# A change to a kernel

A Trainium2 kernel in Tile. Each change is traced through the code before it is run; then its result is given, and at the end why.

## The inputs

From the reference program:

~~~python
D_MODEL = 1024
BATCH = 1
SEQ = 512
DEPTH = 2
CTX_LEN = 256
GRID_W = 64
EPS = 1e-6
NEG_INF = -1e30
GLA_HEADS = 6
GLA_DK = 32
GLA_DV = 64
GLA_LOWRANK = 16
GLA_TAU = 16.0
GLA_CHUNK = 16
ROPE_BASE = 10000.0
SC_WIDTH = 256
SC_GROUPS = 4
NA_HEADS = 6
NA_DH = 64
NA_WIN_ROWS = 8
NA_WIN_COLS = 16
FFN_DIM = 2816
GLA_QK = GLA_HEADS * GLA_DK
GLA_V = GLA_HEADS * GLA_DV
NA_W = NA_HEADS * NA_DH
MIX_WIDTH = GLA_V + SC_WIDTH + NA_W
IN_SPLIT = (GLA_QK, GLA_QK, GLA_V, GLA_LOWRANK, GLA_LOWRANK, GLA_V,
            SC_WIDTH, SC_WIDTH, SC_WIDTH, NA_W, NA_W, NA_W)
IN_WIDTH = 2 * GLA_QK + 2 * GLA_V + 2 * GLA_LOWRANK + 3 * SC_WIDTH + 3 * NA_W
DEPTH_2 = 1
HEAD_DIM = 64
Q_BLOCK = 128
A_HEADS = 4
A_PATTERNS = ((128, 1), (512, 4), (2048, 16))
A_GROUPS = 3
A_WIDTH = A_HEADS * HEAD_DIM
B_HEADS = 4
B_WIDTH = B_HEADS * HEAD_DIM
IDX_HEADS = 4
IDX_DIM = 64
TOPK_MAX = 256
C_HEADS = 4
C_WIDTH = C_HEADS * HEAD_DIM
C_LORA_W = 32
C_LORA_A = 32
C_LORA_G = 64
C_LORA_V = 16
def setup_inputs(seed=0):
    out = dict(first_inputs(seed))
    for name, value in second_inputs(seed + 1).items():
        if name != "x":
            out[name + "_2"] = value
    return out
def setup_inputs(seed=0):
    import zlib
    import numpy as np
    out = dict(_drawn_inputs(seed))
    spreads = {}
    factors = {'gla_bg_fw': 8.0,
     'gla_bg_bw': 8.0,
     'gla_norm_g': 2.813,
     'sc_conv_b': 3.597,
     'na_rpb': 51.031,
     'ffn_conv_b': 2.854}
    for name, (base, spread) in spreads.items():
        noise = np.random.default_rng([zlib.crc32(name.encode()), seed]).standard_normal(out[name].shape)
        drawn = base * np.exp(spread * noise) if base else spread * noise
        out[name] = jnp.asarray(drawn.astype(out[name].dtype))
    for name, factor in factors.items():
        out[name] = (out[name] * factor).astype(out[name].dtype)
    return out
~~~

## The kernel

This version passes the check below. Parts that the changes do not touch are left out, as marked.

~~~python
import math
from contextlib import ExitStack
import numpy as np
import concourse.bacc as bacc
import concourse.bass as bass
import concourse.tile as tile
from concourse import bass_utils
from concourse import mybir
class Weave:
    HOP = 0.12
    def __init__(s, limits):
        s.tasks, s.lim = [], dict(limits)
        s.use = {r: 0 for r in limits}
        s.free = {e: 0.0 for e in "PAVGD"}
# ... lines 15 to 90 left out
        s.time = max(s.free.values())
cP, cA, cV, cG, cD, cN = (lambda c, e=e: (e, c) for e in "PAVGDN")
FT = mybir.dt.float32
FR = mybir.dt.float32r
# ... lines 95 to 116 left out
class K:
    def __init__(self, tc, ap, st):
        self.tc, self.nc, self.ap, self.st = tc, tc.nc, ap, st
        self.tab, self.since = None, []
    def pool(self, name, bufs=1, psum=False):
        if psum:
            return self.st.enter_context(self.tc.tile_pool(name=name, bufs=bufs, space=PSUM))
        return self.st.enter_context(self.tc.tile_pool(name=name, bufs=bufs))
# ... lines 125 to 129 left out
        return self.bp.tile(list(shape), FT, tag="g2", name="g2", bufs=NG2)
    def hl(self, i):
        return tuple(Tokens(x[:, i], c[:, i]) for x, c in zip(self.x2, self.hc))
# ... lines 133 to 168 left out
        (eng_lo or nc.vector).tensor_tensor(lo, x, hi.bitcast(FT), op=OP.subtract)
# ... lines 170 to 203 left out
    tiles = lambda *qs: [4 * q + i for i in range(4) for q in qs]
# ... lines 205 to 229 left out
def split_raw(k, raw, pool, tags, bufs):
    nc = k.nc
    n = raw.shape[1]
    hi, lo = (pool.tile([128, WN if pool is k.wpool else n], FR, tag=t, name=t, bufs=bufs)[:, :n] for t in tags)
# ... lines 234 to 236 left out
    nc.vector.tensor_tensor(lo, raw, hi.bitcast(FT), op=OP.subtract)
# ... lines 238 to 246 left out
def ada_piece(k, l, j):
    nc = k.nc
    both = None
    for h in range(2):
        src = k.ap["w_ada"][j, h]
        yield "+", "b", 1
        raw = [k.b3()[:, :512] for _ in range(2)]
# ... lines 254 to 324 left out
def norm_stats(k, x, sl, rs, after):
    nc = k.nc
    N = sl.stop - sl.start
    acc = [k.b3()[:, :N] for _ in range(2)]
# ... lines 329 to 339 left out
        ps = k.ps("at", [128, NL])[:, :n]
# ... lines 341 to 378 left out
class Gla:
# ... lines 380 to 448 left out
    def states(g):
        k, nc, V = g.k, g.k.nc, g.V
        W = (256, 256, 128)
        st = [[k.b3() for _ in range((6 * W[i]) // NT)] for i in range(3)]
# ... lines 453 to 577 left out
            tp = k.ps("at", [128, n, 128])
# ... lines 579 to 588 left out
        o = k.ps("at", [128, 128])
# ... lines 590 to 606 left out
        st = k.lpool.tile([128, 4, 2], FT, tag="nast", name="nast", bufs=4)
# ... lines 608 to 610 left out
            S[h] = k.ps("at", [128, 512])
# ... lines 612 to 640 left out
        S = k.ps("at", [128, 2, 256])
        for h in range(2):
            nc.tensor.matmul(S[:, h], qx[:, h], s.kk[p][:, CTX], start=True, stop=True)
        st = k.lpool.tile([128, 4, 2], FT, tag="nast", name="nast", bufs=4)
# ... lines 645 to 680 left out
        ps.append(k.ps("at", [128, NCX])[:M])
# ... lines 682 to 686 left out
        st, sp = i == 0, i == n - 1
# ... lines 688 to 695 left out
def dense_turns(k, src, kcs, xs, turns, M=128):
# ... lines 697 to 700 left out
    all_ = [p for t in turns for p in t[0]]
# ... lines 702 to 708 left out
        ps[1] = k.ps("at", [128, NCX])[:M]
    for j, (parts, waits, before, evac) in enumerate(turns):
# ... lines 711 to 721 left out
        if j == len(turns) - 1:
# ... lines 723 to 728 left out
def layer(k, w, l, x, xt, src):
# ... lines 730 to 791 left out
    def blk(j, ctx, evac, M=128):
        first = l == 0 and len(last) < 2
        if len(hn) > 1 and not last:
            turns = [([u], [t], None, evac if u[0] else None) for u, t in zip(full, hn)]
            t = w.add(dense_turns, k, k.ap["w_in_t"][l, j], range(8), h, turns, M, after=xt0[:7], bg=1)
# ... lines 797 to 801 left out
    g.Vt, a.Vt = ([k.b3() for _ in range(3)] for _ in range(2))
    om = [k.b3() for _ in range(8)]
# ... lines 804 to 893 left out
        tw.append(w.add(g.weights, c, after=gr + tc[n - 2:n - 1] * (n > 1), res=("g",)))
# ... lines 895 to 947 left out
    x = [k.b3() for _ in range(8)]
# ... lines 949 to 955 left out
    def closing(src, kcs, xs, q, waits, after, rate, first=None):
        done = [[None] * 8 for _ in units]
# ... lines 958 to 968 left out
        for m in range(8):
# ... lines 970 to 972 left out
            else:
                ev = plus(m, q, units[0])
                turns = [(units[0], [waits], None, marked(m, ev)), (units[1], (), last[7], plus(m, q, units[1]))]
                done[1][m] = w.add(lead, m, dense_turns(k, src(m), kcs, xs, turns), after=after(m), bg=1)
# ... lines 977 to 987 left out
    ys = [[None, None] for _ in range(22)]
# ... lines 989 to 997 left out
    def act(j):
# ... lines 999 to 1003 left out
        uh, ul = k.b3(FR), k.b3(FR)
# ... lines 1005 to 1010 left out
    for t, (j0, j1) in enumerate(((0, 8), (8, 15), (15, 22))):
        for j in range(j0, j1):
            pair = []
            for ab in range(2):
                dense_args = k, k.ap["ffn_up"][l, j, ab], range(8), h2
                if j == 0:
                    ev = [up(j, ab, u) for u in units] if upd else [None, up(j, ab)]
                    pair.append(w.add(dense_turns, *dense_args, [(u, [t], None, e) for u, t, e in zip(units, hn2, ev)], after=xw[:-1], bg=1))
                else:
                    pair.append(w.add(dense, *dense_args, upd, up(j, ab), 128, hn2, after=xw[:-1], bg=1))
                more(0.5)
            ut[j] = w.add(act, j, after=pair)
# ... lines 1023 to 1065 left out
def t2(k, shape=(128, 512), dt=FT):
    return k.b3p.tile(list(shape), dt, tag="t2", name="t2", bufs=k.NT2)
def t1(k, shape=(128, 256), dt=FT):
    return k.b2p.tile(list(shape), dt, tag="t1", name="t1", bufs=k.NT1)
def dense2(k, j, evac, halves=False):
# ... lines 1071 to 1074 left out
    for ts in (slice(0, 256), slice(256, 512)) if halves else (T4,):
        for kc in range(8):
            yield cP(0.32 if halves else 0.64)
            k.mm3([(ps[:, ts], ts)], tuple(t[:, kc:kc + 1] for t in w), [kc], k.x2, kc == 0, kc == 7)
# ... lines 1079 to 1081 left out
def values2(k, name, j, kcs, n, store):
    nc = k.nc
    xh, xl = k.x2
# ... lines 1085 to 1100 left out
class StageC:
# ... lines 1102 to 1126 left out
        ps = k.ps("at", [128, 512])
        nc.tensor.matmul(ps, k.c["lora"][:, i, p * 128:(p + 1) * 128], s.sm[6], start=True, stop=True)
        return ps
    def prepare(s, p):
# ... lines 1131 to 1162 left out
        ss = k.ps("at", [128, 512])
# ... lines 1164 to 1200 left out
        AX = [t2(k) for _ in range(4)]
# ... lines 1202 to 1222 left out
        bs = k.ps("at", [128, 512])
# ... lines 1224 to 1246 left out
        ps = k.ps("at", [128, 4, 128])
# ... lines 1248 to 1256 left out
        tp = k.ps("at", [128, 2, 128])
# ... lines 1258 to 1267 left out
            xp = k.ps("at", [128, 2, 128])
# ... lines 1269 to 1276 left out
            dp = k.ps("at", [128, 2, 2, 128])
# ... lines 1278 to 1296 left out
        tp = k.ps("at", [128, 4, 128])
# ... lines 1298 to 1308 left out
        ps = k.ps("at", [128, 4, 128])
# ... lines 1310 to 1316 left out
        mv = k.ps("at", [128, 2, 64])
# ... lines 1318 to 1330 left out
        ta = k.ps("at", [128, 2, 128])
# ... lines 1332 to 1339 left out
        ra = k.ps("at", [128, 4, 128])
# ... lines 1341 to 1371 left out
    def scan(s, p):
        k, nc, o = s.k, s.k.nc, s.o[p]
        St = [k.b2p.tile([128, 128], FT, tag="St", name="St", bufs=4) for _ in range(2)]
# ... lines 1375 to 1383 left out
                y = k.ps("at", [128, 2, 128])
# ... lines 1385 to 1407 left out
        mu = k.ps("at", [128, 512])
# ... lines 1409 to 1417 left out
        va = k.ps("at", [128, 512])
# ... lines 1419 to 1429 left out
def stage_vb(k):
    nc = k.nc
    k.vb = [t1(k) for _ in range(4)]
# ... lines 1433 to 1437 left out
class StageD:
    def __init__(s, k):
# ... lines 1440 to 1442 left out
        s.c = [{} for _ in range(4)]
# ... lines 1444 to 1467 left out
    def steps(s):
# ... lines 1469 to 1500 left out
        s.yo = [t2(k) for _ in range(2)]
# ... lines 1502 to 1623 left out
def padded(k, dst, n, order=False):
    nc = k.nc
    def evac(ps):
        dst[n] = [t2(k) for _ in range(2)]
# ... lines 1628 to 1644 left out
class StageA:
# ... lines 1646 to 1649 left out
    def values(s, g):
        k, nc = s.k, s.k.nc
        v = s.v[g] = [t1(k) for _ in range(4)]
# ... lines 1653 to 1659 left out
        s.v[g] = [t1(k) for _ in range(4)]
# ... lines 1661 to 1671 left out
        S1 = k.ps("at", [128, 2, 2, 128])
# ... lines 1673 to 1675 left out
            S0[h] = k.ps("at", [128, 512])
# ... lines 1677 to 1679 left out
        st = k.b2p.tile([128, 8, 2], FT, tag="st", name="st", bufs=6)
# ... lines 1681 to 1706 left out
        tp1 = k.ps("at", [128, 4, 128])
# ... lines 1708 to 1710 left out
            tp = k.ps("at", [128, 4, 128])
# ... lines 1712 to 1734 left out
class StageB:
# ... lines 1736 to 1739 left out
    def index(s, i):
# ... lines 1741 to 1763 left out
        for _ in range(16):
# ... lines 1765 to 1780 left out
        st = k.b2p.tile([128, 8, 2], FT, tag="st", name="st", bufs=6)
# ... lines 1782 to 1817 left out
class Merge:
# ... lines 1819 to 1828 left out
    def split(s):
        k = s.k
        s.x = [], []
        for i in range(2):
            h, l = t2(k, dt=FR), t2(k, dt=FR)
# ... lines 1834 to 1878 left out
class OutProj:
    def __init__(s, k, acc, x2d):
# ... lines 1881 to 1883 left out
        k.x1 = [[None] * 2 for _ in range(4)]
        s.st = [None] * 4
    def split(s, m):
        k, nc = s.k, s.k.nc
        h, l = (t[:, m] for t in k.x2)
# ... lines 1889 to 1892 left out
    def weights(s, h, q):
        k, nc = s.k, s.k.nc
        raw, = yield from load_raw(k, [k.ap["w2_out"][h, q]], 1024)
        for a in range(2):
            r = raw[:, a * 512:(a + 1) * 512]
            hi, lo = t2(k, dt=FR), t2(k, dt=FR)
# ... lines 1899 to 1909 left out
    def product(s, t, h):
        k, nc = s.k, s.k.nc
        mh, ml = k.x2
        ts = slice(t * 128, (t + 1) * 128)
        yield "+", "at", 1
        ps = k.ps("at", [128, 512])
# ... lines 1916 to 1931 left out
        st = s.st[t]
# ... lines 1933 to 1949 left out
            tp = k.ps("at", [128, 2, 128])
# ... lines 1951 to 1964 left out
    def add(s, w, parts, after):
        k, nc = s.k, s.k.nc
        def ln():
            yield cN(3.0)
            s.g, s.b = ([t1(k) for _ in range(4)] for _ in range(2))
# ... lines 1970 to 2009 left out
    V.tensor_tensor(le, bc(io[:, None, 128:160], 4, 32), bc(gs[:, :, None], 4, 32), op=OP.not_equal)
    V.scalar_tensor_tensor(le, le, -1e30, lg[:, :, 4:36], op0=OP.mult, op1=OP.add)
    m8 = R("m8r", 4, 8)
    ix = R("ix", 4, 8, dt=mybir.dt.uint32)
    for t in range(4):
        V.max(m8[:, t], le[:, t])
    for t in range(4):
        V.max_index(ix[:, t], m8[:, t], le[:, t])
    e = R("ex", 4, 2)
    V.tensor_copy(e, ix[:, :, 0:2])
    oh, one = R("oh", 4, 2, 32), R("oh2", 4, 32)
    V.tensor_tensor(oh, bc(io[:, None, None, 0:32], 4, 2, 32), bc(e[:, :, :, None], 4, 2, 32), op=OP.is_equal)
    V.tensor_tensor(one, oh[:, :, 0], oh[:, :, 1], op=OP.add)
    rp = k.ps("at", [128, 5, 32])
    flat = lambda x: x.rearrange("p a b -> p (a b)")
    nc.tensor.matmul(flat(rp[:, 0:4]), k.c["trist"], flat(one), start=True, stop=False)
    V.tensor_copy(pre[:, 1], one[:, 0])
    for t in range(1, 4):
        V.tensor_tensor(pre[:, t + 1], pre[:, t], one[:, t], op=OP.add)
    nc.tensor.matmul(flat(rp[:, 0:4]), k.c["ones"], flat(pre[:, 0:4]), start=False, stop=True)
    nc.tensor.matmul(rp[:, 4], k.c["ones"], pre[:, 4], start=True, stop=True)
    nx, suf = R("nx", 32), R("suf", 32)
    tmp, tm2, rj, xj, q, blk = R("tmp", 4, 2, 32), R("tm2", 4, 2, 32), R("rj", 4, 2), R("xj", 4, 2), R("q", 4, 2), R("blk", 4, 2)
    V.tensor_tensor(tmp, oh, bc(rp[:, 0:4, None, :], 4, 2, 32), op=OP.mult)
    V.tensor_reduce(rj, tmp, axis=AX.X, op=OP.add)
    V.tensor_scalar(q, rj, 1.0 / 64, -31.5 / 64, op0=OP.mult, op1=OP.add)
    V.tensor_scalar(q, q, MAGIC, -MAGIC, op0=OP.add, op1=OP.add)
    V.scalar_tensor_tensor(rj, q, -64.0, rj, op0=OP.mult, op1=OP.add)
    k.row = R("row", 4, 2)
    V.tensor_scalar(k.row, rj, 1.0, None, op0=OP.add)
    k.blk0, k.blk = R("blk0", 4, 2), blk
    V.scalar_tensor_tensor(k.blk0, q, 64.0, e, op0=OP.mult, op1=OP.add)
    ei = R("ei", 49)
    yield
    k.order(k.rows_made, V.tensor_scalar(nx, rp[:, 4], 1.0 / 64, -32.5 / 64, op0=OP.mult, op1=OP.add).ins)
    V.tensor_scalar(nx, nx, -0.25, MAGIC, op0=OP.max, op1=OP.add)
    V.tensor_scalar(nx, nx, -MAGIC, None, op0=OP.add)
    f = R("f", 4)
    V.tensor_reduce(f[:, 0:1], nx[:, EARLY:32], axis=AX.X, op=OP.max)
    V.scalar_tensor_tensor(nx[:, SWAP:SWAP + 1], f[:, 0:1], 0.0, nx[:, SWAP:SWAP + 1], op0=OP.is_equal, op1=OP.add)
    V.tensor_tensor_scan(suf[:, ::-1], k.c["ones"][:, 0:32], nx[:, ::-1], 0.0, op0=OP.mult, op1=OP.add)
    for i in (0, 8):
        cm = R("cm", 8, 32)
        V.tensor_tensor(cm, bc(suf[:, None, :], 8, 32), bc(io[:, i:i + 8, None], 8, 32), op=OP.is_gt)
        V.tensor_reduce(ei[:, i:i + 8], cm, axis=AX.X, op=OP.add)
    V.tensor_scalar(ei[:, 0:16], ei[:, 0:16], 1.0, 0.0, op0=OP.subtract, op1=OP.max)
    V.tensor_scalar(ei[:, 16:17], suf[:, 0:1], 1.0, None, op0=OP.subtract)
    V.tensor_scalar(f[:, 1:2], ei[:, 0:1], float(SWAP), None, op0=OP.subtract)
    V.tensor_scalar(f[:, 2:3], f[:, 1:2], -1.0, None, op0=OP.mult)
    V.tensor_scalar(ei[:, 17:49], io[:, 0:32], ei[:, 0:1], f[:, 2:3], op0=OP.is_equal, op1=OP.mult)
    V.tensor_tensor(ei[:, 17:49], ei[:, 17:49], io[:, 0:32], op=OP.add)
    V.tensor_copy(ei[:, 17 + SWAP:18 + SWAP], ei[:, 0:1])
    k.eid = R("eid", 49, dt=I32)
    V.tensor_copy(k.eid, ei)
    V.tensor_tensor(nx, suf, nx, op=OP.subtract)
    V.tensor_tensor(tm2, oh, bc(nx[:, None, None, :], 4, 2, 32), op=OP.mult)
    V.tensor_reduce(xj, tm2, axis=AX.X, op=OP.add)
    pl, p2 = R("pl", 4, 2), R("p2", 4, 2)
    V.tensor_scalar(pl, e, ei[:, 0:1], f[:, 2:3], op0=OP.is_equal, op1=OP.mult)
    V.tensor_scalar(p2, e, float(SWAP), f[:, 1:2], op0=OP.is_equal, op1=OP.mult)
    V.tensor_tensor(pl, pl, p2, op=OP.add)
    V.tensor_tensor(pl, pl, e, op=OP.add)
    V.tensor_tensor(xj, xj, q, op=OP.add)
    V.scalar_tensor_tensor(xj, xj, 31.0, pl, op0=OP.add, op1=OP.subtract)
    V.scalar_tensor_tensor(blk, q, 0.0, xj, op0=OP.is_gt, op1=OP.mult)
    V.tensor_tensor(blk, blk, pl, op=OP.add)
    sl = R("sl", 4, 2)
    V.scalar_tensor_tensor(sl, blk, 64.0, rj, op0=OP.mult, op1=OP.add)
    k.slot = R("slot", 4, 2, dt=I32)
    V.tensor_copy(k.slot, sl)
    gate, d = R("gate", 4, 2), R("dd", 4, 2)
    k.gate = gate
    V.tensor_reduce(gm, gt, axis=AX.X, op=OP.add)
    V.reciprocal(gm, gm)
    V.tensor_tensor(d[:, :, 0:1], m8[:, :, 1:2], m8[:, :, 0:1], op=OP.subtract)
    k.act(d[:, :, 0:1], d[:, :, 0:1], AF.Exp)
    V.tensor_scalar(d[:, :, 1:2], d[:, :, 0:1], 1.0, None, op0=OP.add)
    V.reciprocal(d[:, :, 1:2], d[:, :, 1:2])
    V.tensor_tensor(gate[:, :, 0:1], d[:, :, 1:2], gm[:, :, None], op=OP.mult)
    V.tensor_tensor(gate[:, :, 1:2], gate[:, :, 0:1], d[:, :, 0:1], op=OP.mult)
# ... lines 2090 to 2099 stand in the diff
        w = big(k)
        load = lambda w=w, j=j: k.nc.sync.dma_start(w, src(j, slice(0, 2048)))
        for c in range(4):
            out[4 * j + c] = w[:, c * 512:c * 512 + 512]
        loads.append(load) if j in late else load()
    return loads
PARTS = (0, 2, 1, 3, 4, 5)
def rows(k, blks, blk):
    nc, n = k.nc, len(blks)
    z = k.c2.tile([128, 3, 8], FT, tag="z", name="z", bufs=2)
    oh = [t1(k, [128, 4 // n, n, 64]) for _ in range(n)]
    for i, b in enumerate(blks):
        nc.vector.scalar_tensor_tensor(z[:, 0], blk.rearrange("p a b -> p (a b)"), b, k.row.rearrange("p a b -> p (a b)"), op0=OP.is_equal, op1=OP.mult)
        zz = z[:, 1 + i, 0:4]
        nc.vector.tensor_tensor(zz, z[:, 0, 0::2], z[:, 0, 1::2], op=OP.add)
        for j, o in enumerate(oh):
            m = 4 // n
            k.rows_made = nc.vector.tensor_tensor(o[:, :, i], k.c["iotas"][:, None, 1:65].to_broadcast([128, m, 64]),
                                                  zz[:, j * m:j * m + m, None].to_broadcast([128, m, 64]), op=OP.is_equal).ins
    out = []
    def part(i, after=None):
        h, i0 = i // 2, i % 2 * 2
        ps = k.ps("gl", [128, 2, 64 * n])
        for c in range(2):
            cs = slice((i0 + c) * 128, (i0 + c + 1) * 128)
            for t in range(4):
                mm = nc.tensor.matmul(ps[:, c], k.x1[t][h][:, cs], oh[t * n // 4][:, t % (4 // n)].rearrange("p a b -> p (a b)"),
                                      start=(t == 0), stop=(t == 3)).ins
                if after and c + t == 0:
                    k.order(after, mm)
        out.append(t1(k, [128, 2, 64 * n]))
        (nc.vector.tensor_copy if i % 2 else nc.scalar.copy)(out[-1], ps)
    return out, [lambda *a, i=i: part(i, *a) for i in range(4)]
# ... lines 2133 to 2140 stand in the diff
            k.x1[t][i] = k.gtp.tile([128, 512], FR, tag="gt", name="gt", bufs=9)
            nc.vector.tensor_tensor(k.x1[t][i], x, h[:, i].bitcast(FT), op=OP.subtract)
        k.x1h.append(h)
def join_rows(k):
    for t in range(4):
        for i in range(2):
            x = k.x1[t][i]
            k.x1[t][i] = k.gtp.tile([128, 512], FT, tag="gt", name="gt", bufs=9)
            k.nc.vector.tensor_tensor(k.x1[t][i], x.bitcast(FT), k.x1h[t][:, i].bitcast(FT), op=OP.add)
def rows4(k, blks, blk):
    nc = k.nc
    z = k.c2.tile([128, 8], FT, tag="z4", name="z4", bufs=2)
    zz = k.c2.tile([128, 4, 4], FT, tag="zz", name="zz", bufs=2)
    for i, b in enumerate(blks):
        nc.vector.scalar_tensor_tensor(z, blk.rearrange("p a b -> p (a b)"), b, k.row.rearrange("p a b -> p (a b)"), op0=OP.is_equal, op1=OP.mult)
        nc.vector.tensor_tensor(zz[:, :, i], z[:, 0::2], z[:, 1::2], op=OP.add)
    oh = []
    for t in range(4):
        o = t1(k, [128, 4, 64], FR)
        nc.vector.tensor_tensor(o, k.c["iotas"][:, None, 1:65].to_broadcast([128, 4, 64]), zz[:, t, :, None].to_broadcast([128, 4, 64]), op=OP.is_equal)
        oh.append(o.rearrange("p a b -> p (a b)"))
    out = []
    def part(i, after=None):
        if i % 2 == 0:
            k.gps = k.ps("gl", [128, 2, 256])
        cs = slice(i % 4 * 128, i % 4 * 128 + 128)
        for t in range(4):
            for j, x in enumerate((k.x1h[t][:, i // 4], k.x1[t][i // 4])):
                mm = nc.tensor.matmul(k.gps[:, i % 2], x[:, cs], oh[t], start=(t + j == 0), stop=(t + j == 4)).ins
                if after and t + j == 0:
                    k.order(after, mm)
        if i % 2:
            for a, copy in ((0, nc.scalar.copy), (1, nc.vector.tensor_copy)):
                out.append(t1(k))
                copy(out[-1], k.gps[:, a])
    return out, [lambda *a, i=i: part(i, *a) for i in range(8)]
def expert_block(k, x, W, ydst, queue, fill=()):
    nc = k.nc
    gu = k.ps("mm", [128, 512])
    for kc in range(8):
        nc.tensor.matmul(gu[0:64], x(kc), W(kc), start=(kc == 0), stop=(kc == 7))
        last = nc.tensor.matmul(gu[64:128], x(kc), W(8 + kc), start=(kc == 0), stop=(kc == 7)).ins
    GU = k.ep.tile([128, 512], FT, tag="GU", name="GU", bufs=2)
    k.act(GU[0:64], gu[0:64], AF.Silu)
    nc.vector.tensor_copy(GU[64:128], gu[64:128])
    n = (len(fill) + 1) // 2
    for f in fill[:n]:
        f(last)
    ht = k.ps("at", [128, 4, 128])
    for i in range(4):
        last = nc.tensor.transpose(ht[:, i], GU[:, i * 128:(i + 1) * 128], k.c["ident"]).ins
    HT = k.ep.tile([128, 4, 64], FT, tag="HT", name="HT", bufs=2)
    nc.scalar.copy(HT, ht[:, :, 0:64])
    nc.vector.tensor_tensor(HT, HT, ht[:, :, 64:128], op=OP.mult)
    for f in fill[n:]:
        f(last)
    yd = k.ps("mc", [128, 512])
    for kc in range(4):
        nc.tensor.matmul(yd[0:64], HT[:, kc], W(16 + 2 * kc), start=(kc == 0), stop=(kc == 3))
        nc.tensor.matmul(yd[64:128], HT[:, kc], W(17 + 2 * kc), start=(kc == 0), stop=(kc == 3))
    Y = k.ep.tile([128, 512], FT, tag="Y", name="Y", bufs=2)
    nc.scalar.copy(Y, yd)
    for h in range(2):
        queue.dma_start(ydst[:, h * 512:(h + 1) * 512], Y[h * 64:(h + 1) * 64])
def experts(k, W, routing):
    nc = k.nc
    order = list(range(SWAP + 1)) + [32] + list(range(SWAP + 1, 32))
    xs = {}
    def gather(i, blk):
        bs = order[i:i + (4 if 4 <= i < 32 else 2)]
        t, parts = (rows4 if len(bs) == 4 else rows)(k, bs, blk)
        for a in range(len(bs)):
            if len(bs) == 4:
                xs[i + a] = lambda kc, a=a: t[kc][:, a * 64:a * 64 + 64]
            else:
                xs[i + a] = lambda kc, a=a: t[kc // 2][:, kc % 2, a * 64:a * 64 + 64]
        return parts
    def load(p):
        W.append([None] * 24)
        if p < EARLY:
            load_parts(k, W[p], PARTS, lambda j, c: k.ap["w_exp"][p, j][:, c])
            return
        e = nc.values_load(k.eid[0:1, 17 + p:18 + p], engines=(mybir.EngineType.SP,), min_val=0, max_val=31)
        load_parts(k, W[p], PARTS, lambda j, c: k.ap["w_exp"][bass.ds(e, 1), j].rearrange("a p n -> (a p) n")[:, c])
    for f in gather(0, k.blk0):
        f()
    drain(routing)
    for i, b in enumerate(order):
        p = b if b < 32 else SWAP
        if 0 < p < 30 and b < 32:
            load(p + 2)
        if b == 31:
            n = nc.values_load(k.eid[0:1, 16:17], min_val=0, max_val=15)
        if b == 30:
            t = big(k)
            ln2 = [[t[:, (2 * a + h) * 512:(2 * a + h + 1) * 512] for h in range(2)] for a in range(2)]
            for a in range(2):
                nc.sync.dma_start(t[:, a * 1024:(a + 1) * 1024], k.ap["ln2"][a])
        if i == 0:
            fill = gather(2, k.blk)
            fills = [fill[:2], fill[2:]]
        elif i == 2:
            split_rows(k)
            fill = gather(4, k.blk)
            fills = [fill[:4], fill[4:]]
        elif i % 4 == 0 and i < 32:
            if i == 28:
                join_rows(k)
            fill = gather(i + 4, k.blk)
            n = len(fill) // 4
            fills = [fill[a * n:a * n + n] for a in range(4)]
        elif i == 32:
            fills = [[]]
        expert_block(k, xs.pop(i), W[p].__getitem__, k.yd[b * 64:(b + 1) * 64], nc.scalar if i > 30 else nc.gpsimd, fills.pop(0))
        if order[i + 1:i + 2] != [32]:
            W[p] = None
        if i == 0:
            load_parts(k, W[2], PARTS[k.NEW2 - 6:], lambda j, c: k.ap["w_exp"][2, j][:, c])
            gates(k)
    beyond(k, n)
    return ln2
def beyond(k, n):
    tc, nc = k.tc, k.nc
    with tc.For_i(0, n, 1) as i:
        ec = k.ep.tile([1, 1], I32, tag="ec", name="ec", bufs=1)
        nc.vector.tensor_copy(ec, k.eid[0:1, bass.ds(i + 1, 1)])
        bc = k.ep.tile([128, 1], FT, tag="bc", name="bc", bufs=1)
        nc.vector.tensor_copy(bc, k.c["iotas"][:, bass.ds(i + 33, 1)])
        e = nc.values_load(ec, min_val=0, max_val=31)
# ... lines 2270 to 2276 stand in the diff
        for f in parts:
            f()
# ... lines 2279 to 2284 stand in the diff
        d = k.diag[t]
        for j in range(2):
            nc.gpsimd.tensor_scalar(d[:, j], k.c["ident"], k.gate[:, t, j:j + 1], None, op0=OP.mult)
def finish(k, ln2, out):
    nc = k.nc
    g, b = ln2
    halves = [slice(0, 512), slice(512, 1024)]
    ps = [[k.ps(n, [128, 512]) for n in ns] for ns in (("mm", "mm"), ("gl", "gl"), ("at", "at"), ("at", "mc"))]
    for t in range(4):
        for h in range(2):
            nc.tensor.matmul(ps[t][h], k.adiag, k.x1[t][h], start=True, stop=False)
    ys = []
    for t in range(4):
        y = big(k)
        ys.append((y[:, 0:1024], y[:, 1024:2048]))
        for j in range(2):
            nc.gpsimd.indirect_dma_start(out=ys[t][j], out_offset=None, in_=k.yd,
                                         in_offset=bass.IndirectOffsetOnAxis(ap=k.slot[:, t, j:j + 1], axis=0))
    for t in range(4):
        st = k.c2.tile([128, 16], FT, tag="lst", name="lst", bufs=4)
        for h, hs in enumerate(halves):
            for j in range(2):
                nc.tensor.matmul(ps[t][h], k.diag[t][:, j], ys[t][j][:, hs], start=False, stop=(j == 1))
            nc.vector.bn_stats(st[:, h * 6:h * 6 + 6], ps[t][h])
        nc.vector.bn_aggr(st[:, 12:14], st[:, 0:12])
        k.act(st[:, 14:15], st[:, 13:14], AF.Ln, bias=k.c["e5"])
        k.act(st[:, 14:15], st[:, 14:15], AF.Exp, scale=-0.5)
        for h, hs in enumerate(halves):
            x = k.x1[t][h]
            nc.vector.scalar_tensor_tensor(x, ps[t][h], st[:, 12:13], g[h], op0=OP.subtract, op1=OP.mult)
            if t == 3 and h == 0:
                nc.vector.scalar_tensor_tensor(x, x, st[:, 14:15], b[h], op0=OP.mult, op1=OP.add)
            else:
                nc.scalar.activation(x, x, AF.Identity, scale=st[:, 14:15])
                (nc.vector if t == 3 else nc.gpsimd).tensor_tensor(x, x, b[h], op=OP.add)
            nc.sync.dma_start(out[t * 128:(t + 1) * 128, hs], x)
def second(k, acc):
    nc = k.nc
    w = Weave({"w": NRAW, "s": NSPL, "mm": 2, "u": 2, "a": 1, "b": 1, "mc": 1, "at": 3, "gl": 2, "d": 1, "ix": 3, "pr": 1})
    od, oc = [None] * 2, [None] * 2
    oa, ob = ([t2(k) for _ in range(2)] for _ in range(2))
    C, D, B, A_ = StageC(k), StageD(k), StageB(k), StageA(k)
    ME = {n: Merge(k, n, o, acc, n == 3) for n, o in ((3, od), (2, oc), (1, ob), (0, oa))}
    users = []
    def dn(j, evac, after=()):
        users.append(w.add(dense2, k, j, evac, len(users) < 2, after=after, bg=1))
        return users[-1]
    cj = {j: dn(b, C.mix(j)) for j, b in ((6, C_L), (2, C_K), (0, C_R), (4, C_V), (3, C_K + 1), (1, C_R + 1), (5, C_V + 1))}
    dx = [dn(D_X + i, D.conv(i)) for i in (2, 3, 0, 1)]
    vb = w.add(stage_vb, k, bg=1)
    bi = [dn(B_IQ + p, padded(k, B.qx, p)) for p in range(2)] + [dn(B_IK, plain(k, B.ik, 0))]
    dz = [dn(D_Z + p, D.gate(p)) for p in range(2)]
    g3 = [dn(GATE + 24 + m, ME[3].gate(m)) for m in range(8)]
    prep, tails = [], [[], []]
    for p in range(2):
        pr = w.add(C.prepare, p, after=[cj[j] for j in (6, p, 2 + p, 4 + p)] + tails[0][1:2], res=("pr",))
        prep.append(pr)
        for c in range(4):
            u = [w.add(C.main, p, c, after=[pr], res=("u",))]
            u.append(w.add(C.side, p, c, after=[pr]))
            tails[p].append(w.add(C.tail, p, c, after=u))
            if len(tails[0] + tails[1]) > 2:
                for x in u:
                    x["after"].append((tails[0] + tails[1])[-3])
    scan = [w.add(C.scan, p, after=tails[p]) for p in range(2)]
    fc = [w.add(C.finish, p, oc, after=[scan[p]]) for p in range(2)]
    st = w.add(D.steps, after=[vb] + dx)
    dec = [w.add(D.decay, h, after=[st], res=("d",)) for h in range(4)]
    prev = []
    for c in range(4):
        lo = w.add(D.local, c, after=[st], res=("d",))
        prev = [w.add(D.state, c, after=[lo] + dec + prev)]
    fd = [w.add(D.finish, p, od, after=prev + dz) for p in range(2)]
    def merge(n, o, g, tail=()):
        M = ME[n]
        sp = w.add(M.split, after=o)
        ws = [None, None]
        parts = []
        for m in range(8):
            if m % 4 == 0:
                ws[m // 4] = w.add(M.weights, m // 4, after=o + list(tail[m + 3:m + 4]))
            parts.append(w.add(M.part, m, after=[sp, ws[m // 4], g[m]] + list(tail[m:m + 1])))
        return parts
    m3 = merge(3, fd, g3)
    ix = [w.add(B.index, i, after=bi + [vb], res=("ix",), bg=2) for i in (3, 2, 1)][::-1]
    bq = [[dn(B_Q + p, padded(k, B.q, p)), dn(B_K + p, plain(k, B.kk, p))] for p in range(2)]
    g2 = [dn(GATE + 16 + m, ME[2].gate(m), after=[m3[m]]) for m in range(8)]
    m2 = merge(2, fc, g2, m3)
    va = [w.add(A_.values, g, bg=1, after=fc) for g in range(3)]
    ab = [w.add(B.attend, p, i, ob, after=bq[p] + ([ix[i - 1]] if i else []) + [vb], res=("b",)) for p in range(2) for i in range(4)]
    pa = [[], []]
    def proj(p, after):
        for g in range(3):
            j = A_QK + p * 6 + g * 2
            pa[p] += [dn(j, padded(k, A_.q, (p, g), True), after), dn(j + 1, plain(k, A_.kk, (p, g), g > 0), after)]
    proj(0, fc)
    aa = [w.add(A_.attend, 0, r, oa, after=pa[0] + va, res=("a",)) for r in range(4)]
    g1 = [dn(GATE + 8 + m, ME[1].gate(m), after=[m2[m]]) for m in range(8)]
    m1 = merge(1, ab, g1, m2)
    proj(1, ab)
    aa += [w.add(A_.attend, 1, r, oa, after=pa[1] + va, res=("a",)) for r in range(4)]
    g0 = [dn(GATE + m, ME[0].gate(m), after=[m1[m]]) for m in range(8)]
    m0 = merge(0, aa, g0, m1)
    OutProj(k, acc, k.x2d).add(w, m0, users + [vb] + va + aa)
    w.add(clear_beyond, k, after=fd)
    w.run()
def final_norm(k, w, x, xt):
    nc = k.nc
    g = k.lpool.tile([128, 8], FT, tag="fng", name="fng")
    nc.gpsimd.dma_start(g, k.ap["final_norm_g"])
    rs = k.b3()
    def tile_(i, sl):
        n, j0 = sl.stop - sl.start, sl.start // 128
        t = k.b2()[:, :n]
        yield cV(0.1 + n * 0.0014)
        nc.vector.scalar_tensor_tensor(t, x[i][:, sl], g[:, i:i + 1], rs[:, sl], op0=OP.mult, op1=OP.mult)
        yield cA(0.15 + n * 0.0008)
        hi = k.x2[0][:, i, sl]
        nc.scalar.copy(hi, t)
        yield cV(0.1 + n * 0.0012)
        nc.vector.tensor_tensor(k.x2[1][:, i, sl], t, hi.bitcast(FT), op=OP.subtract)
        yield cP(0.11 * n / 128)
        tp = k.ps("at", [128, n // 128, 128])
        for j in range(n // 128):
            nc.tensor.transpose(tp[:, j], t[:, j * 128:(j + 1) * 128], k.c["ident"])
        o = k.b2([128, n // 128, 128])
        yield cA(0.15 + n * 0.0008)
        nc.scalar.copy(o, tp)
        yield cN(0.1)
        nc.scalar.dma_start(k.x2d[:, j0:j0 + n // 128, i * 128:(i + 1) * 128], o)
    for sl, ts in zip((slice(0, 256), slice(256, 512)), xt):
        st = w.add(norm_stats, k, x, sl, rs, ts)
        for i in range(8):
            w.add(tile_, i, sl, after=[st])
def body(tc, ap):
    nc = tc.nc
    with ExitStack() as st:
        k = K(tc, ap, st)
        k.dp = st.enter_context(tc.tile_pool(name="dr", bufs=1, space=bass.MemoryType.DRAM))
        k.xd = k.dp.tile([8, 128, NT], FT, name="xd", tag="xd")
        k.x2d = k.dp.tile([128, 4, 1024], FT, name="x2d", tag="x2d")
        k.csd = k.dp.tile([2, 128, 1024], FT, name="csd", tag="csd")
        k.vd = k.dp.tile([2, 512, 256], FT, name="vd", tag="vd")
        k.yd = k.dp.tile([NB * 64, 1024], FT, name="yd", tag="yd")
        k.pp = k.pool("pm", psum=True)
        k.gpool = k.pool("g")
        consts(k)
        right = lambda st, name: st.enter_context(tc.tile_pool(name=name, bufs=1, side="right"))
        sw = ExitStack()
        sb = ExitStack()
# ... lines 2435 to 2441 stand in the diff
                o, k.st = k.st, s1
                k.cpool, k.lpool = k.pool("c"), k.pool("l")
                k.bp = k.pool("b")
                k.st = o
                ada_prep(k)
                x = [k.b3() for _ in range(8)]
                w = Weave({"w": NRAW, "b": 4, "s": NSPL, "mm": 2, "at": 1, "g": 1, "o": 1})
                def start(i, t):
                    yield cD(1.1)
                    nc.sync.dma_start(t, ap["xT"][i])
                    yield cN(2.2)
                xt = [[w.add(start, i, x[i]) for i in range(8)]]
                k.gla_load = gla_consts(k)
                k.half, k.turn = 0, {"done": True, "end": 0.0}
                k.mcx = k.ps("mc", [128, 2, NCX])
                k.adat = {}
                k.junk = k.cs.rearrange("p a b -> p (a b)").bitcast(mybir.dt.bfloat16)
                for l in range(2):
                    x, xt = layer(k, w, l, x, xt, None if l else ap["xT"])
                final_norm(k, w, x, xt)
                w.run()
                s0.close()
                k.wpool = right(sw, "w2")
        k.c2, k.gtp = k.pool("c2"), k.pool("gt")
        k.b2p = k.pool("b2")
        k.c3, k.b3p = (sb.enter_context(tc.tile_pool(name=n, bufs=1)) for n in ("c3", "b3"))
        k.brp = right(sw, "br")
        k.NT2, k.NT1, k.NEW, k.NEW2, k.turns = 34, 20, 6, 9, -1
        consts2(k)
        acc = [t2(k) for _ in range(8)]
# ... lines 2472 to 2481 stand in the diff
        routing = router(k)
        next(routing)
        finish(k, experts(k, W, routing), ap["out"])
def f32(a):
    return np.ascontiguousarray(a, dtype=np.float32)
def hostprep(I):
    o={}; f=f32
    o['c2']=f(np.stack([I['c'][0].reshape(8,128).T, I['c_ctx'].reshape(8,128).T],-1))
    o['b_ada']=f(I['b_ada'].reshape(2,48,128).transpose(0,2,1))
    wa=I['w_ada']
    o['w_ada']=f(wa[0,:,:2048].reshape(2,4,128,8,256).transpose(3,0,2,1,4).reshape(8,2,128,1024))
    o['w_adaH']=f(wa.reshape(2,2,512,24,2,128).transpose(0,3,1,5,4,2).reshape(2,24,2,128,1024))
    o['w_adaF']=f(wa[1].reshape(1024,48,128).transpose(1,2,0))
    cb=np.stack([I['c'][0],I['c_ctx']]).reshape(2,2,512).transpose(1,0,2).reshape(2,1,1024)
    o['cb']=f(np.broadcast_to(cb,(2,128,1024)))
    for n in('norm_mix_g','norm_ffn_g'): o[n]=f(I[n].reshape(2,8,128).transpose(0,2,1))
    o['xT']=f(np.concatenate([I['x'][0],I['ctx'][0]],0).T.reshape(8,128,768))
    w=I['w_in']
    def blkT(w):
        K,M=w.shape[-2:]; l=w.shape[:-2]
        v=w.reshape(l+(K//128,128,M//128,128)); n=len(l)
        return f(v.transpose(tuple(range(n))+(n+2,n+1,n,n+3)).reshape(l+(M//128,128,K)))
    z=np.zeros((2,1024,96),np.float32)
    cols=[w[:,:,768:800],z, w[:,:,192:320], w[:,:,0:128], w[:,:,320:384], w[:,:,128:192], w[:,:,2336:2720], w[:,:,1952:2336], w[:,:,800:1184], w[:,:,1440:1696], w[:,:,1696:1952], w[:,:,1184:1440]]
    o['w_in_t']=blkT(np.concatenate(cols,-1))
    wv=np.concatenate([w[:,:,384:768],w[:,:,2720:3104]],-1)
    o['w_in_v']=f(wv.reshape(2,2,4,128,3,256).transpose(0,4,1,3,2,5).reshape(2,3,2,128,1024))
    wg=np.zeros((2,32,384),np.float32)
    wf,wb=I['gla_wg2_fw'],I['gla_wg2_bw']
    wg[:,0:16,0:128]=wf[:,:,0:128]; wg[:,16:32,128:256]=wb[:,:,0:128]; wg[:,0:16,256:320]=wf[:,:,128:]; wg[:,16:32,320:384]=wb[:,:,128:]
    o['gla_wg2']=wg
    bf,bb=I['gla_bg_fw'],I['gla_bg_bw']
    o['gla_bg']=f(np.stack([bf[:,:128],bb[:,:128],np.concatenate([bf[:,128:],bb[:,128:]],-1)],-1))
    ng=I['gla_norm_g']; o['gla_norm_g']=f(np.concatenate([ng,ng],-1)[:,:,None])
    o['sc_w']=f(np.concatenate([I['sc_conv_w'],I['sc_conv_b'][:,None]],1).reshape(2,4,2,128).transpose(0,3,2,1))
    o['w_out']=blkT(I['w_out'])
    up=blkT(I['ffn_w_up']); o['ffn_up']=f(up.reshape(2,2,22,128,1024).transpose(0,2,1,3,4))
    o['ffn_cw']=f(np.concatenate([I['ffn_conv_w'],I['ffn_conv_b'][:,None]],1).reshape(2,4,44,128).transpose(0,3,2,1))
    dn=I['ffn_w_down'].reshape(2,22,128,8,128)
    D=np.zeros((2,3,8,128,1024),np.float32)
    for t,(a,b) in enumerate(((0,8),(8,15),(15,22))): D[:,t,:,:,:(b-a)*128]=dn[:,a:b].transpose(0,3,2,1,4).reshape(2,8,128,-1)
    o['ffn_dn']=D
    t=np.arange(512); nf=8
    inv=(np.float32(10000.0)**(-np.arange(nf,dtype=np.float32)/np.float32(nf))).astype(np.float32)
    ang=np.concatenate([(t//64).astype(np.float32)[:,None]*inv,(t%64).astype(np.float32)[:,None]*inv],-1).astype(np.float32)
    fi=(np.arange(128)%32)//2
    o['cos']=f(np.cos(ang)[:,fi].T); o['sin']=f(np.sin(ang)[:,fi].T)
    R=np.zeros((128,128),np.float32); i=np.arange(0,128,2); R[i+1,i]=-1; R[i,i+1]=1
    o['rotT']=R
    j,ii=np.meshgrid(np.arange(128),np.arange(128),indexing='ij')
    o['m_f']=f((j<ii)*1.0+(j==ii)*2.0); o['m_u']=(j>ii).astype(np.int32)
    p=np.arange(128)
    o['hm4']=f((p[:,None]//32)==np.arange(4)); o['hm2']=f((p[:,None]//64)==np.arange(2))
    o['bd4']=f((p[:,None]//32)==(np.arange(256)//64)); o['bd2']=f(((p[:,None]//32)%2)==(np.arange(128)//64))
    rpb=I['na_rpb']; c=np.arange(64); cs=np.clip(c-8,0,48)
    tab=np.zeros((2,3,128,6,256),np.float32)
    for pat,b in enumerate((0,1,3)):
        w0=min(max(16*b-8,0),32)
        r=np.arange(8)[:,None,None,None]; cc=(16*b+np.arange(16))[None,:,None,None]; r2=np.arange(8)[None,None,:,None]; c2=(w0+np.arange(32))[None,None,None,:]
        dr=np.broadcast_to(r2-r+7,(8,16,8,32)).reshape(128,256); dc=np.broadcast_to(np.clip(c2-cc+15,0,30),(8,16,8,32)).reshape(128,256)
        ok=np.broadcast_to((c2>=cs[cc])&(c2<cs[cc]+16),(8,16,8,32)).reshape(128,256)
        tab[:,pat]=np.where(ok[None,:,None],rpb[:,:,dr,dc].transpose(0,2,1,3),np.float32(-1e30))
    o['na_bias']=f(tab.reshape(2,3,128,3,2,256).transpose(0,1,3,2,4,5))
    o['final_norm_g']=f(I['final_norm_g'].reshape(8,128).T)
    return o
OFF={}
o=0
for n,s in (('a_qkv',2304),('b_qkv',768),('b_idx_q',256),('b_idx_k',64),('b_idx_w',4),('c_in',896),('d_z',256),('d_xbc',512),('d_dt',4),('gates',4096)):
    OFF[n]=o; o+=s
def hostprep2(I):
    o={}; f=f32
    w=I['w_in_2'][0]
    sl=lambda n,a,b: w[:,OFF[n]+a:OFF[n]+b]
    cols=[sl('c_in',0,896),sl('d_z',0,256),sl('d_xbc',0,512),sl('b_idx_q',0,256),sl('b_idx_k',0,64),sl('b_idx_k',0,64),sl('b_qkv',0,512)]
    aq=sl('a_qkv',0,2304).reshape(1024,3,3,2,128)
    cols.append(aq[:,0:2].transpose(0,3,2,1,4).reshape(1024,12*128))
    cols.append(sl('gates',0,4096))
    W=np.concatenate(cols,1); MB=W.shape[1]//128
    assert MB==64,MB
    o['w2_t']=f(W.reshape(8,128,MB,128).transpose(2,1,0,3).reshape(MB,128,1024))
# ... lines 2562 to 2614 left out
    I = {n: np.asarray(a) for n, a in inputs.items()}
# ... lines 2616 to 2629 left out
~~~

## The check

Each version is built for the chip and then run in the instruction-level simulator with its race detector on. The run must end, and the outputs must be finite and agree with the reference within bounds. A version can fail by a data race, a semaphore race, a deadlock, NaN or inf, wrong values, a read of memory that it has not written, or a refusal by the build. The simulator fills memory that was never written with NaN and refuses most reads of bytes that still belong to an earlier tile. Tile gives a tile its slot at its first write; tiles of one tag take their slots in the order in which the code first writes them, while other ready work may be reordered; a deadlock over slots is found when the kernel is built. The race detector takes semaphore waits and drains, with what follows from them, as order. Queue order serves between TensorE's matmuls and transposes, except in the row-tile case below; on another engine it does not order a compute instruction's write after an earlier compute instruction's read, whatever the distance. It also counts as data races, when nothing orders them, two engines on one PSUM bank and 32-partition quadrant, reads included; two matmuls from different row tiles of one tiling mode into one bank and quadrant; and two Pool instructions in which different Q7 cores both read or both write the same 16 partitions, the cores being counted from each operand's start partition. A wait on an engine's compute instruction covers its earlier compute instructions. Most reads of SBUF or PSUM bytes last written under another tensor's name are refused, padding included.

## Change 1, to the kernel above

~~~diff
--- before.py
+++ after.py
@@ -2090,10 +2090,14 @@
 def big(k):
     k.turns = (k.turns + 1) % (k.NEW + k.NEW2)
     if k.turns < k.NEW - 1:
-        return k.ep.tile([128, 2048], FT, tag="ew", name="ew", bufs=k.NEW - 1)
+        return k.epr.tile([128, 2048], FT, tag="ew", name="ew", bufs=k.NEW - 1)
+    if k.turns == k.NEW + k.NEW2 - 2:
+        k.pair = k.hp.tile([128, 2, 2048], FT, tag="x2l", name="ewp")
+        return k.pair[:, 0]
     if k.turns == k.NEW + k.NEW2 - 1:
-        return k.ep.tile([128, 2048], FT, tag="ewb", name="ewb")
-    return k.ep2.tile([128, 2048], FT, tag="ew2", name="ew2", bufs=k.NEW2)
+        pair, k.pair = k.pair, None
+        return pair[:, 1]
+    return k.ep2.tile([128, 2048], FT, tag="ew2", name="ew2", bufs=k.NEW2 - 1)
 def load_parts(k, out, js, src, late=()):
     loads = []
     for j in js:
@@ -2133,8 +2137,9 @@
 def split_rows(k):
     nc = k.nc
     k.x1h = []
+    x1h = k.hp.tile([128, 4, 2, 512], FR, tag="x2h", name="x1h")
     for t in range(4):
-        h = k.ep.tile([128, 2, 512], FR, tag="x1h", name="x1h", bufs=4)
+        h = x1h[:, t]
         for i in range(2):
             x = k.x1[t][i]
             nc.scalar.copy(h[:, i], x)
@@ -2270,7 +2275,7 @@
         w = [None] * 6
         def weights(n):
             if w[n // 4] is None:
-                w[n // 4] = k.ep.tile([128, 2048], FT, tag="ew", name="ew", bufs=k.NEW - 1)
+                w[n // 4] = k.epr.tile([128, 2048], FT, tag="ew", name="ew", bufs=k.NEW - 1)
                 nc.sync.dma_start(w[n // 4], k.ap["w_exp"][bass.ds(e, 1), n // 4].rearrange("a p n -> (a p) n"))
             return w[n // 4][:, n % 4 * 512:n % 4 * 512 + 512]
         t, parts = rows(k, [bc], k.blk)
@@ -2279,6 +2284,7 @@
         expert_block(k, lambda kc: t[kc // 2][:, kc % 2], weights, k.yd[bass.ds(i * 64 + 2112, 64)], nc.scalar)
 def gates(k):
     nc = k.nc
+    k.diag = [k.ep.tile([128, 2, 128], FT, tag="dg", name="dg", bufs=4) for _ in range(4)]
     k.adiag = k.ep.tile([128, 128], FT, tag="ad", name="ad")
     nc.gpsimd.tensor_scalar(k.adiag, k.c["ident"], ALPHA, None, op0=OP.mult)
     for t in range(4):
@@ -2435,7 +2441,7 @@
         with ExitStack() as s1:
             if True:
                 s0 = ExitStack()
-                k.hp = right(sw, "h")
+                k.hp = right(st, "h")
                 k.x2 = tuple(k.hp.tile([128, 8, 512], FR, tag=n, name=n) for n in ("x2h", "x2l"))
                 k.wpool, hc = right(s0, "w"), right(s0, "hc")
                 k.hc = tuple(hc.tile([128, 8, NCX], FR, tag=n, name=n) for n in ("hch", "hcl"))
@@ -2472,10 +2478,10 @@
         second(k, acc)
         sw.close()
         sb.close()
-        k.ep, k.ep2 = right(st, "ep"), k.pool("ep2")
+        k.x2 = None
+        k.epr, k.ep2, k.ep = right(st, "epr"), k.pool("ep2"), k.pool("ep")
         W = [[None] * 24 for _ in range(3)]
         src = lambda p: lambda j, c: ap["w_exp"][p, j][:, c]
-        k.diag = [k.ep.tile([128, 2, 128], FT, tag="dg", name="dg", bufs=4) for _ in range(4)]
         load_parts(k, W[0], PARTS, src(0))
         load_parts(k, W[1], PARTS, src(1))
         load_parts(k, W[2], PARTS[:k.NEW2 - 6], src(2))
~~~

### Trace

1. The diff, hunk by hunk.
- `big`: "ew" moves to pool `epr`. Turn NEW+NEW2-2 allocates `k.pair` [128,2,2048] FT in `k.hp` under tag "x2l" and returns half 0. The next turn returns half 1, replacing "ewb". "ew2" gets bufs NEW2-1.
- `split_rows`: one tile [128,4,2,512] FR in `k.hp` under tag "x2h" replaces four "x1h" tiles in `ep`.
- `beyond`: "ew" comes from `epr`.
- `gates`: the four "dg" tiles are allocated here.
- `body`, first hunk: `k.hp` is entered on `st` instead of `sw`, so it lives to the end.
- `body`, second hunk: `k.x2 = None`; a new right pool `epr`; `ep` becomes a default-side pool; the `k.diag` line is removed.

2. The ring in `big`, with `NEW, NEW2, turns = 6, 9, -1`. The period is 15.
- Before: turns 0-4 took "ew" (5 slots), turns 5-13 took "ew2" (9 tiles, 9 slots), turn 14 took "ewb".
- After: turns 0-4 take "ew" (5 slots), turns 5-12 take "ew2" (8 tiles, `bufs=8`), turns 13 and 14 take the pair.
- There are still 15 places, but two of them now share one tile and one release.

3. Do the new tiles fit their tags? An x2 tile is 8×512×4 = 16384 bytes per partition. The pair is 2×2048×4 = 16384 and `x1h` is 4×2×512×4 = 16384. Each tag has one slot, which `k.x2[1]` and `k.x2[0]` must release first. Their printed last users (`OutProj.split`, `product`) belong to `second`, before the expert phase. The start of `router` is left out.

4. Space in the expert phase, per partition.
- Before: ew 40 + ewb 8 + ew2 72 + x1h 16 = 136 KiB.
- After: ew 40 + ew2 64 + hp 32 = 136 KiB.
- In the earlier phases `hp` was already open, so nothing grows there.
- On the right side `hp` stays at the bottom, with `w2` and `br` above it, and `sw.close()` closes those two before `epr` opens. On the left side `ep2` and `ep` open after `sb.close()`.
- The small `ep` tags only change side. The full total cannot be formed from the printed lines.

5. The `big` calls, numbered in trace order, with `PARTS = (0, 2, 1, 3, 4, 5)`.
- W0 takes calls 0-5 and W1 takes 6-11. W2 takes `PARTS[:3]` as calls 12, 13, 14, which are parts 0, 2, 1.
- Pair A therefore holds W2 parts 2 and 1, and both halves are written in the prologue.
- After block i=0, `PARTS[3:]` gives calls 15-17, turns 0-2.
- Expert p holds calls 6p to 6p+5 up to expert 31 (calls 186-191). The guard `0 < p < 30 and b < 32` loads 3 to 31.
- At `b == 30`, call 192 (turn 12, "ew2") holds `ln2`.
- `finish` makes calls 193, 194, 195, 196, which are turns 13, 14, 0, 1.

6. Can a pair allocation wait on its own readers? Pair turns are calls 13+15m and 14+15m.
- Calls 28, 29 are expert 4, positions 4 and 5 (parts 4, 5). Calls 43, 44 are expert 7, positions 1 and 2. Calls 58, 59 are expert 9, and calls 178, 179 are expert 29, positions 4 and 5.
- Since 13+15m mod 6 is 1 or 4, a pair never straddles two experts.
- Pair B (expert 4) is traced by `load(4)` at the start of block 2 and needs pair A released. Pair A is read by the `gu` matmuls of block 2, which are traced later.
- The passing code has the same forward dependency per slot: call 28 waited for call 13's "ew2" slot, which block 2 reads. Call 28 now also waits for call 14's readers, `W(4..7)` in the same `gu` loop.
- Block 2's own weights (calls 12-17) are traced before call 28 and take slots freed by expert 0. Its inputs `xs[2]` come from `gather(2)`. None of these needs pair B, so the wait ends.
- Expert 7's pair waits for expert 4's parts 4 and 5, both read in block 4's `yd` loop. Calls 42-47 are traced at block 5, after those reads, so no cycle forms.

7. The SWAP expert is read twice, because `order` puts block 32 after it and `W[p]` is kept. The value of SWAP is left out. Its tiles are released after block 32, which issues no load (`b < 32` fails). A load traced at block SWAP that waits on those tiles gates only expert SWAP+2. Block 32 needs `W[SWAP]` and its gathered rows, neither of which depends on expert SWAP+2's data.

8. `split_rows` and its readers. At i=2 ScalarE writes `h[:, i]` = `x1h[:, t, i]` for t 0-3 and i 0-1, covering all 16384 bytes under the name "x1h". VectorE then reads `h[:, i].bitcast(FT)`. `rows4` reads `k.x1h[t][:, i // 4]` and slices `cs`, a [128,128] FR view with partition dim 0 intact. `join_rows` at i=28 is the last reader. Every read follows a write in trace order, and the first write waits for the release of `k.x2[0]`. The operands stay in SBUF with the same engines and dtype as before.

9. Is the pair read before it is written? Each half is filled by `dma_start(w, src(j, slice(0, 2048)))`, a contiguous 8 KiB run per partition, before `W(n)` slices it. The two DMAs write disjoint bytes.

10. `finish` with the pair. `ys[0]` is half 0 and `ys[1]` is half 1 of one tile. `y[:, 0:1024]` and `y[:, 1024:2048]` are [128,1024] runs, each written by an indirect gather before the `diag` matmuls read it. `ys[1]` now starts 8192 bytes into the tile. A nonzero destination offset was already in use for j=1. The slot's previous tenant is the pair from calls 178, 179, released after block 29, before `beyond`. `ln2` is an "ew2" tile, and no later call takes that tag.

11. `gates`. `k.diag` is bound before the loop `d = k.diag[t]`, and `gates` runs at i=0, long before `finish`. Four tiles share four slots. Tile gives a slot at first write, which is still the GpSimd `tensor_scalar`. No instruction or wait is added or removed.

12. `beyond` uses six "ew" tiles per trip over 5 slots with `bufs=k.NEW - 1` as before. Both call sites name `epr`, so the tag stays in one pool. The sixth tile (part 5) waits for part 0, which the `gu` loop finishes reading before `yd` asks for part 5.

13. Weighing. No printed line gives a fault that is certain. Sizes match the reused tags exactly, the space is unchanged at 136 KiB, and the slot waits resolve. The riskiest new access is the write of pair B into the "x2l" slot while block 2 still has to read pair A. It is closed by the `gu` loop of `expert_block`, which reads both halves using only tiles loaded before call 28. What remains possible is a build refusal over pool placement, or a deadlock over slots found at build. The forecast is a pass.

Verdict before the run: it passes the check (chance of passing: 69 in 100).

### Result

The version passed the check. It also gave the right result on a Trainium2 chip.

## Why change 1 passed

A near version deadlocked:

~~~text
DeadlockException: Deadlock detected!
Tile ew_23647 (needed by I-23567, BassTileLoopBlock from kernel.py::2268) is waiting for a slot of tag 'ew' (without tag= or offset=, a tile's tag is its name) of pool 'epr' (bufs=5); only 1 of that tag's slots is held (by ew_23457), but this control-flow block can't start until as many are free as its body uses.
If the tiles on a line above must be live at the same time, raise bufs= for their tag or give some of them another tag.
  line 2628, in kernel: with tile.TileContext(nc) as tc:
~~~

From that version to this one:

~~~diff
--- before.py
+++ after.py
@@ -2096,5 +2096,6 @@
         return k.pair[:, 0]
     if k.turns == k.NEW + k.NEW2 - 1:
-        return k.pair[:, 1]
+        pair, k.pair = k.pair, None
+        return pair[:, 1]
     return k.ep2.tile([128, 2048], FT, tag="ew2", name="ew2", bufs=k.NEW2 - 1)
 def load_parts(k, out, js, src, late=()):
@@ -2203,5 +2204,5 @@
         nc.tensor.matmul(yd[0:64], HT[:, kc], W(16 + 2 * kc), start=(kc == 0), stop=(kc == 3))
         nc.tensor.matmul(yd[64:128], HT[:, kc], W(17 + 2 * kc), start=(kc == 0), stop=(kc == 3))
-    Y = k.ep.tile([128, 512], FT, tag="Y", name="Y")
+    Y = k.ep.tile([128, 512], FT, tag="Y", name="Y", bufs=2)
     nc.scalar.copy(Y, yd)
     for h in range(2):
@@ -2472,5 +2473,5 @@
         k.c3, k.b3p = (sb.enter_context(tc.tile_pool(name=n, bufs=1)) for n in ("c3", "b3"))
         k.brp = right(sw, "br")
-        k.NT2, k.NT1, k.NEW, k.NEW2, k.turns = 34, 20, 6, 10, -1
+        k.NT2, k.NT1, k.NEW, k.NEW2, k.turns = 34, 20, 6, 9, -1
         consts2(k)
         acc = [t2(k) for _ in range(8)]
@@ -2478,4 +2479,5 @@
         sw.close()
         sb.close()
+        k.x2 = None
         k.epr, k.ep2, k.ep = right(st, "epr"), k.pool("ep2"), k.pool("ep")
         W = [[None] * 24 for _ in range(3)]
~~~

The weak point is the entry of the loop in `beyond`. Its body allocates six "ew" tiles over 5 slots. The deciding rule comes from the message: the block "can't start until as many are free as its body uses".

`big` cycles with `% (k.NEW + k.NEW2)`. The 32 experts make calls 0-191. Call 192 is `t = big(k)` at `b == 30`, holding `ln2`, which `finish` reads after the loop.

With `NEW, NEW2` at 6, 9 the period is 15. Then 192 mod 15 = 12, an "ew2" tile. The last "ew" tiles before the loop are calls 180-184 (expert 30), done before `beyond`.

The near version has `NEW2` at 10, so the period is 16. Then 192 mod 16 = 0, `k.turns < k.NEW - 1` holds, and `ln2` takes an "ew" slot. The loop waits for that slot, and its release waits for `finish`. This fits "only 1 of that tag's slots is held"; `ew_23457` is likely the `ln2` tile. The same tag choice in `big` and the same `beyond` lines pass here because the change keeps period 15, giving "ew2" 8 slots beside the pair. Reverting that constant alone: not run.

The trace in hindsight. The forecast was right, but step 13 did not name the loop entry, where the near version failed. Step 5 held the deciding count (call 192, turn 12, "ew2"), and step 10 noted the tag. Step 12 checked reuse within a trip, not that all 5 "ew" slots are free at loop entry.

Step 6 is false in "(calls 12-17) ... take slots freed by expert 0": that holds for calls 15-17. Call 12 takes an unused "ew2" slot, calls 13-14 the "x2l" slot.

Steps 3 (start of `router`), 4 (total space) and 7 (SWAP) rested on left-out lines. The pass settles the doubts over pool placement and slot deadlock.

To carry over. When a change alters a round-robin allocator whose tags are also used inside a `For_i` body, number the calls and find the tag of every tile that lives across the loop. Such a tile, if the body does not use it, must leave free as many slots of that tag as the body uses.
